# A change to a kernel

A Trainium2 kernel in Tile for eight cores. Each change is traced through the code before it is run; then its result is given, and at the end why.

## The inputs

From the reference program:

~~~python
D_MODEL = 2048
BATCH = 1
SEQ = 256
DEPTH = 1
D_MIX = D_MODEL
ATTN_HEADS = 8
HEAD_DIM = 128
D_ATTN = ATTN_HEADS * HEAD_DIM
SGU_GROUPS = 8
SGU_GROUP_DIM = (D_MIX - D_ATTN) // SGU_GROUPS
D_SGU = SGU_GROUPS * SGU_GROUP_DIM
D_IN = 3 * D_ATTN + 2 * D_SGU
MOBA_BLOCK = 256
MOBA_TOPK = 3
Q_CHUNK = 32
SGU_CHUNK = 128
D_FF = 5632
EPS = 1e-6
NEG_INF = -1e30
kernel_name = 'hymba_moba_sgu_macaron'
_drawn_inputs = setup_float32
def setup_float32(seed: int = 0) -> dict:
    key = jax.random.key(0)
    ks = jax.random.split(key, 20)
    n = lambda k, shape, s: jax.random.normal(k, shape, jnp.float32) * s
    gain = lambda k, shape: 1.0 + 0.05 * jax.random.normal(k, shape, jnp.float32)
    L = DEPTH
    return {
        'x': n(ks[0], (BATCH, SEQ, D_MODEL), 1.0),
        'ffn1_norm': gain(ks[1], (L, D_MODEL)),
        'ffn1_w_gate': n(ks[2], (L, D_MODEL, D_FF), D_MODEL ** -0.5),
        'ffn1_w_up': n(ks[3], (L, D_MODEL, D_FF), D_MODEL ** -0.5),
        'ffn1_w_down': n(ks[4], (L, D_FF, D_MODEL), D_FF ** -0.5),
        'mix_norm': gain(ks[5], (L, D_MODEL)),
        'w_in': n(ks[6], (L, D_MODEL, D_IN), D_MODEL ** -0.5),
        'q_norm': gain(ks[7], (L, HEAD_DIM)),
        'k_norm': gain(ks[8], (L, HEAD_DIM)),
        'sgu_ln_gain': gain(ks[9], (L, D_SGU)),
        'sgu_ln_bias': n(ks[10], (L, D_SGU), 0.02),
        'sgu_w_spatial': n(ks[11], (L, SGU_GROUPS, SGU_CHUNK, SGU_CHUNK), 0.5 * SGU_CHUNK ** -0.5),
        'sgu_b_spatial': 1.0 + 0.1 * jax.random.normal(ks[12], (L, SGU_GROUPS, SGU_CHUNK), jnp.float32),
        'attn_out_gain': gain(ks[13], (L, D_ATTN)),
        'sgu_out_gain': gain(ks[14], (L, D_SGU)),
        'w_out': n(ks[15], (L, D_MIX, D_MODEL), D_MIX ** -0.5),
        'ffn2_norm': gain(ks[16], (L, D_MODEL)),
        'ffn2_w_gate': n(ks[17], (L, D_MODEL, D_FF), D_MODEL ** -0.5),
        'ffn2_w_up': n(ks[18], (L, D_MODEL, D_FF), D_MODEL ** -0.5),
        'ffn2_w_down': n(ks[19], (L, D_FF, D_MODEL), D_FF ** -0.5),
    }
def setup_float32(seed=0):
    import zlib
    import numpy as np
    out = dict(_drawn_inputs(seed))
    spreads = {}
    factors = {'sgu_ln_gain': 7.062, 'sgu_ln_bias': 34.419, 'ffn2_norm': 3.972}
    for name, (base, spread) in spreads.items():
        noise = np.random.default_rng([zlib.crc32(name.encode()), seed]).standard_normal(out[name].shape)
        drawn = base * np.exp(spread * noise) if base else spread * noise
        out[name] = __import__('jax').numpy.asarray(drawn.astype(out[name].dtype))
    for name, factor in factors.items():
        out[name] = (out[name] * factor).astype(out[name].dtype)
    return out
def setup_inputs():
    return {k: jnp.asarray(v).astype(jnp.bfloat16) for k, v in setup_float32(0).items()}
~~~

## The kernel

This version passes the check below.

~~~python
import contextlib
from concourse import bass, mybir
F32 = mybir.dt.float32
BF16 = mybir.dt.bfloat16
ACT = mybir.ActivationFunctionType
ALU = mybir.AluOpType
AX = mybir.AxisListType
SH = ("core_a", "core_b", "hbm")
EPS = 1e-6
NEG = -1e30
D = 2048
FS = 704
CH = ((0, 256), (256, 512), (512, 704))
DEPTH = 5
def input_shard_spec():
    col = (None, None, SH)
    row = (None, SH, None)
    return {
        "ffn1_w_gate": col, "ffn1_w_up": col, "ffn1_w_down": row,
        "ffn2_w_gate": col, "ffn2_w_up": col, "ffn2_w_down": row,
        "sgu_ln_gain": (None, SH), "sgu_ln_bias": (None, SH),
        "sgu_w_spatial": (None, SH, None, None), "sgu_b_spatial": (None, SH, None),
        "attn_out_gain": (None, SH), "sgu_out_gain": (None, SH),
    }
def kernel(tc, ins, outs):
    nc = tc.nc
    out = outs[0]
    groups = [list(range(8))]
    v, s, g, t = nc.vector, nc.scalar, nc.gpsimd, nc.tensor
    with contextlib.ExitStack() as st:
        pool = st.enter_context(tc.sbuf_pool(name="const", bufs=1))
        wp = st.enter_context(tc.sbuf_pool(name="weights", bufs=1))
        work = st.enter_context(tc.sbuf_pool(name="work", bufs=2))
        sm = st.enter_context(tc.sbuf_pool(name="small", bufs=2))
        pb = st.enter_context(tc.psum_pool(name="pb", bufs=1))
        def bank(tag, shape=(128, 512)):
            return pb.tile(list(shape), F32, name=f"bk{tag}", tag=tag)
        ntb = [0]
        def tbank(tag=None):
            ntb[0] += 1
            return pb.tile([128, 4, 128], BF16, name="tb", tag=tag or ("T" if ntb[0] % 2 else "X"))
        E = mybir.EngineType
        st.enter_context(tc.manual_schedule(engines={E.PE, E.SP, E.Activation, E.DVE, E.Pool}))
        ident = pool.tile([128, 128], BF16, name="ident")
        v.memset(ident[:], 1.0)
        g.affine_select(out=ident[:], in_=ident[:], pattern=[[-1, 128]], compare_op=ALU.is_equal, fill=0.0, base=0, channel_multiplier=1)
        one = pool.tile([128, 512], BF16, name="one")
        v.memset(one[:], 1.0)
        mhalf = pool.tile([128, 2], F32, name="mhalf")
        v.memset(mhalf[:], -0.5)
        xs = [[pool.tile([128, 512], BF16, name=f"xs{h}{c}") for c in range(4)] for h in range(2)]
        xv = ins["x"][0].rearrange("(h p) (c f) -> p h c f", p=128, f=512)
        vec1 = pool.tile([16, 128], BF16, name="vec1")
        s.dma_start(out=vec1[:], in_=ins["ffn1_norm"][0].rearrange("(k p) -> k p", p=128))
        s.dma_start(out=xs[1][0][:], in_=xv[:, 1, 0])
        loads, hold = [], []
        def data_dep(d, on):
            tc.add_manual_dep(d.ins, on.ins.name,
                              mybir.DependencyInfo(mybir.DependencyClass.Sync, mybir.DependencyReason.DATA),
                              reason="load order")
        def ld(out_, in_, depth=DEPTH):
            d = nc.sync.dma_start(out=out_, in_=in_)
            while hold:
                data_dep(d, hold.pop())
            if len(loads) >= depth:
                data_dep(d, loads[-depth])
            loads.append(d)
        gu = [wp.tile([128, 2, FS], BF16, name=f"gu{k}") for k in range(16)]
        dn = [wp.tile([128, D], BF16, name=f"dn{k}") for k in range(6)]
        def load_gu(n, k):
            for j, u in enumerate(("gate", "up")):
                yield ld(gu[k][:, j], ins[f"{n}_w_{u}"][0, k * 128:(k + 1) * 128, :], 4 if n == "ffn2" and k < 3 else DEPTH)
        def load_dn(n, k, c):
            r = 128 if k < 5 else 64
            ld(dn[k][0:r, c * 1024:(c + 1) * 1024], ins[f"{n}_w_down"][0, k * 128:k * 128 + r, c * 1024:(c + 1) * 1024], 4)
        def load_ffn2():
            for k in range(16):
                yield from load_gu("ffn2", k)
            for c in range(2):
                for k in range(6):
                    yield load_dn("ffn2", k, c)
        ld(xs[0][0][:], xv[:, 0, 0])
        for k in range(16):
            list(load_gu("ffn1", k))
            if k in (1, 4, 8):
                for h in range(2):
                    ld(xs[h][(k + 2) // 3][:], xv[:, h, (k + 2) // 3])
        for k in range(6):
            for c in range(2):
                load_dn("ffn1", k, c)
        pid = nc.sync.partition_id()
        w1 = [wp.tile([128, 3, 4, 128], BF16, name=f"w1{k}") for k in range(4)]
        w2 = [wp.tile([128, 2, 4, 128], BF16, name=f"w2{k}") for k in range(4)]
        wiv = ins["w_in"][0].rearrange("(k p) (j c) -> p j k c", p=128, j=5)
        for k in range(4):
            for i, j in ((0, 0), (1, 1), (2, 4)):
                ld(w1[k][:, i], wiv[:, j, 4 * k:4 * k + 4, bass.ds(pid * 128, 128)], 4)
        for k in range(4):
            for i, j in ((0, 2), (1, 3)):
                ld(w2[k][:, i], wiv[:, j, 4 * k:4 * k + 4, bass.ds(pid * 128, 128)], 4)
        wo = [wp.tile([128, 4, 256], BF16, name=f"wo{i}") for i in range(4)]
        wov = ins["w_out"][0].rearrange("(k p) (j c) -> p j k c", p=128, j=2)
        for i in range(4):
            for j in range(2):
                ld(wo[i][:, :, j * 128:(j + 1) * 128], wov[:, j, 4 * i:4 * i + 4, bass.ds(pid * 128, 128)], 4)
        aT = [[pool.tile([128, 2, 128], BF16, name=f"aT{h}{i}") for i in range(3)] for h in range(2)]
        for h in range(2):
            v.memset(aT[h][2][64:128, 1], 0.0)
        v.memset(dn[5][64:128, :], 0.0)
        mask = pool.tile([128, 256], BF16, name="mask")
        v.memset(mask[:], 0.0)
        g.affine_select(out=mask[:], in_=mask[:], pattern=[[-1, 256]], compare_op=ALU.is_ge, fill=NEG, base=128, channel_multiplier=1)
        dm = pool.tile([128, 1], F32, name="dm")
        def table(func, after):
            s.activation(out=dm[:], in_=after, func=func)
        table(ACT.Silu, mhalf[:, 0:1])
        pw = bank("X")
        for _ in range(8):
            t.matmul(pw[:], lhsT=one[:, 0:128], rhs=one[:], start=True, stop=True)
        c1 = pool.tile([128, 16], F32, name="c1")
        p = tbank()
        t.transpose(out=p[:, 0, 0:16], in_=vec1[:], identity=ident[0:16, 0:16])
        v.tensor_copy(out=c1[:], in_=p[:, 0, 0:16])
        xT = [[pool.tile([128, 4, 128], BF16, name=f"xT{h}{c}", tag=f"xT{h}{c}") for c in range(4)] for h in range(2)]
        def x_t(h, c):
            p = tbank()
            for i in range(4):
                t.transpose(out=p[:, i], in_=xs[h][c][:, i * 128:(i + 1) * 128], identity=ident[:])
            v.tensor_tensor(out=xT[h][c][:], in0=p[:], in1=c1[:, 4 * c:4 * c + 4].unsqueeze(2).broadcast_to([128, 4, 128]), op=ALU.mult)
        def rsq(out_, in_, eps=EPS):
            v.tensor_scalar(out=out_, in0=in_, scalar1=eps, scalar2=None, op0=ALU.add)
            g.tensor_tensor(out=out_, in0=out_, in1=mhalf[:, 0:out_.shape[1]], op=ALU.pow)
        rs = {}
        xms = [pool.tile([128, 4], F32, name=f"xms{h}") for h in range(2)]
        def x_sq(h, c):
            junk = work.tile([128, 512], BF16, name="junk")
            s.activation(out=junk[:], in_=xs[h][c][:], func=ACT.Square, scale=D ** -0.5, accum_out=xms[h][:, c:c + 1])
        def x_stat(h):
            ms = sm.tile([128, 1], F32, name="ms")
            v.tensor_reduce(out=ms[:], in_=xms[h][:], axis=AX.X, op=ALU.add)
            rs[h] = sm.tile([128, 1], F32, name="rs0")
            rsq(rs[h][:], ms[:])
        def xt(name, shape):
            return [pool.tile(shape, BF16, name=f"{name}{h}") for h in range(2)]
        rs1, ag1, agm, ag2 = xt("rs1", [128, 8, 256]), xt("ag1", [128, 8, 258]), xt("agm", [128, 8, 260]), xt("ag2", [128, 8, 258])
        rs2, agf = ([pool.tile([128, 8, 128], BF16, name=f"{nm}{i}") for i in range(4)] for nm in ("rs2", "agf"))
        bufs = [b for l in (rs1, ag1, agm, ag2, rs2, agf) for b in l]
        cc = st.enter_context(tc.collective(replica_groups=groups, shared_outs=[b[:] for b in bufs], sems=16))
        nsem = [0]
        def xch(dst, src, **kw):
            sem = cc.sems[nsem[0]]
            nsem[0] += 1
            inc = cc.remote_dma_broadcast_einops(dst, src, remote_sem=sem, **kw)
            cc.wait_inc(sem, inc, acquire=[dst])
        def a2a(dst, src):
            xch(dst[:], src[:], rearrange="R p S f -> S p R f")
        def ag(dst, src):
            xch(dst[:], src[:], repeat="R p f -> S p R f")
        def take(it, n):
            last = None
            for _ in range(n):
                e = next(it, it)
                if e is it:
                    break
                last = e
            return last
        def gu_steps(h, lhs, banks):
            for k in range(16):
                for (c0, c1_), b in zip(CH, banks):
                    n = c1_ - c0
                    t.matmul(b[:, 0:2 * n], lhsT=lhs(k), rhs=gu[k][:, :, c0:c1_], start=(k == 0), stop=(k == 15))
                    yield
        def act_pre(h, banks, r):
            a = work.tile([128, FS], BF16, name="a")
            act = work.tile([128, FS], BF16, name="act")
            for (c0, c1_), b in zip(CH, banks):
                n = c1_ - c0
                s.activation(out=a[:, c0:c1_], in_=b[:, 0:n], func=ACT.Silu, scale=r[:])
                v.scalar_tensor_tensor(out=act[:, c0:c1_], in0=b[:, n:2 * n], scalar=r[:], in1=a[:, c0:c1_], op0=ALU.mult, op1=ALU.mult)
            return a, act
        def act_tr(h, act, tag=None):
            for i, (c0, c1_) in enumerate(CH):
                p = tbank(tag)
                t.transpose(out=p[:, 0], in_=act[:, c0:c0 + 128], identity=ident[:])
                m = c1_ - c0 - 128
                t.transpose(out=p[0:m, 1], in_=act[:, c0 + 128:c1_], identity=ident[:])
                if i == 0:
                    s.copy(out=aT[h][0][:], in_=p[:, 0:2])
                elif i == 1:
                    v.tensor_copy(out=aT[h][1][:], in_=p[:, 0:2])
                else:
                    s.copy(out=aT[h][2][:, 0], in_=p[:, 0])
                    s.copy(out=aT[h][2][0:64, 1], in_=p[0:64, 1])
                yield
        def ys_out(ys, n, b):
            o = ys[:, 4 * (n % 2):4 * (n % 2) + 4, (n // 2) * 128:(n // 2) * 128 + 128]
            i = b[:].rearrange("p (r f) -> p r f", r=4)
            if n % 2:
                return s.copy(out=o, in_=i)
            return v.tensor_copy(out=o, in_=i)
        def put_stat(dst, stat):
            v.tensor_copy(out=dst[:, 0:1], in_=stat)
            return v.tensor_tensor(out=dst[:, 1:2], in0=stat, in1=dst[:, 0:1], op=ALU.subtract)
        def gathered_rs(buf, n):
            ms = sm.tile([128, 1], F32, name="gms")
            v.tensor_reduce(out=ms[:], in_=buf[:, :, 256:258], axis=AX.XY, op=ALU.add)
            r = sm.tile([128, 1], F32, name=n)
            rsq(r[:], ms[:])
            return r, ms
        x1 = {}
        def x1_sum(h, tags):
            sq = [work.tile([128, 128], BF16, name=f"sq{j}") for j in range(2)]
            snd = work.tile([128, 258], BF16, name="snd1")
            for j in range(2):
                b = bank(tags[j], (128, 128))
                for r in range(8):
                    t.matmul(b[:], lhsT=rs1[h][:, r, j * 128:(j + 1) * 128], rhs=ident[:], start=(r == 0), stop=False)
                t.matmul(b[:], lhsT=xo2[:, h, j * 128:(j + 1) * 128], rhs=ident[:], start=False, stop=True)
                s.activation(out=sq[j][:], in_=b[:], func=ACT.Square, scale=0.5 * D ** -0.5)
                v.tensor_scalar(out=snd[:, j * 128:(j + 1) * 128], in0=b[:], scalar1=gm[:, j:j + 1], scalar2=None, op0=ALU.mult)
                yield sq, snd
        def x1_send(h, tag, sq, snd):
            b = bank(tag, (128, 1))
            for j in range(2):
                t.matmul(b[:], lhsT=sq[j][:], rhs=one[:, 0:1], start=(j == 0), stop=(j == 1))
            d = put_stat(snd[:, 256:258], b[:])
            ag(ag1[h], snd)
            return d
        def x1_keep(h, tag):
            b = bank(tag, (128, 256))
            for r in range(8):
                t.matmul(b[:], lhsT=ident[:], rhs=rs1[h][:, r], start=(r == 0), stop=False)
                yield
            t.matmul(b[:], lhsT=ident[:], rhs=xo2[:, h], start=False, stop=True)
            x1[h] = pool.tile([128, 256], F32, name=f"x1{h}", tag=f"xT{h}0")
            s.activation(out=x1[h][:], in_=b[:], func=ACT.Copy, scale=0.5)
            yield
        kT = [pool.tile([128, 128], BF16, name=f"kT{h}") for h in range(2)]
        vv = [pool.tile([128, 2, 128], BF16, name=f"vv{h}") for h in range(2)]
        def w_in(h, w, parts):
            ps = [bank(tag, (128, n, 128)) for _, n, tag in parts]
            for k in range(16):
                l = ag1[h][:, k % 8, (k // 8) * 128:(k // 8) * 128 + 128]
                for p, (j, n, _) in zip(ps, parts):
                    t.matmul(p[:], lhsT=l, rhs=w[k // 4][:, j:j + n, k % 4], start=(k == 0), stop=(k == 15))
                yield ps
        CG = 0.044715
        KG = (2 / 3.141592653589793) ** 0.5
        class Mix:
            def __init__(self, h, bs, bg, bo):
                self.h, self.n = h, h + 1
                self.bs, self.bo, self.bg = bs, bo, bg
                self.snd = work.tile([128, 260], BF16, name="msnd")
                self.nst = sm.tile([128, 2], F32, name="mst")
                self.jk = work.tile([128, 128], BF16, name="jk")
            def stat(self):
                h = self.h
                self.r, ms = gathered_rs(ag1[h], "rsm")
                self.em = sm.tile([128, 2], F32, name="em")
                for i, e in enumerate((EPS, 4 * EPS)):
                    v.tensor_scalar(out=self.em[:, i:i + 1], in0=ms[:], scalar1=EPS, scalar2=e, op0=ALU.add, op1=ALU.mult)
                self.rg = sm.tile([128, 1], F32, name="rg")
                v.tensor_scalar(out=self.rg[:], in0=self.r[:], scalar1=CG * KG, scalar2=None, op0=ALU.mult)
            def mask(self):
                n = self.n
                self.ps = bank(self.bs, (128, 256))
                t.matmul(self.ps[:, 0:128 * n], lhsT=ident[:], rhs=mask[:, 256 - 128 * n:256], start=True, stop=False)
            def qk(self, p, pg):
                self.pg = pg
                fs = []
                for j, nm in ((1, "fk"), (0, "fqr")):
                    ms2 = sm.tile([128, 1], F32, name="m" + nm)
                    s.activation(out=self.jk[:], in_=p[:, j], func=ACT.Square, scale=128 ** -0.5, accum_out=ms2[:])
                    f = sm.tile([128, 1], F32, name=nm)
                    v.tensor_scalar(out=f[:], in0=ms2[:], scalar1=self.em[:, 0:1], scalar2=None, op0=ALU.add)
                    g.tensor_tensor(out=f[:], in0=f[:], in1=mhalf[:, 0:1], op=ALU.pow)
                    fs.append(f)
                self.q = work.tile([128, 128], BF16, name="q")
                self.k = work.tile([128, 128], BF16, name="k")
                s.copy(out=self.q[:], in_=p[:, 0])
                v.tensor_scalar(out=self.k[:], in0=p[:, 1], scalar1=fs[0][:], scalar2=None, op0=ALU.mult)
                self.fr = fs[1]
            def fqs(self):
                self.fq = sm.tile([128, 2], F32, name="fq")
                for i, e in enumerate((128 ** -0.5, -(128 ** -0.5))):
                    v.tensor_scalar(out=self.fq[:, i:i + 1], in0=self.fr[:], scalar1=e, scalar2=None, op0=ALU.mult)
            def tq(self):
                self.pq = tbank("T")
                t.transpose(out=self.pq[:, 0], in_=self.q[:], identity=ident[:])
                self.qT = work.tile([128, 128], BF16, name="qT")
                v.tensor_scalar(out=self.qT[:], in0=self.pq[:, 0], scalar1=gqk[:], scalar2=None, op0=ALU.mult)
            def tk(self):
                pk = tbank("X")
                t.transpose(out=pk[:, 0], in_=self.k[:], identity=ident[:])
                s.copy(out=kT[self.h][:], in_=pk[:, 0])
            def score(self):
                n, ps = self.n, self.ps
                for j in range(n):
                    t.matmul(ps[:, j * 128:(j + 1) * 128], lhsT=self.qT[:], rhs=kT[j][:], start=False, stop=(j == n - 1))
            def smax(self):
                n, ps = self.n, self.ps
                mx = sm.tile([128, 1], F32, name="mx")
                v.tensor_reduce(out=mx[:], in_=ps[:, 0:128 * n], axis=AX.X, op=ALU.max)
                self.nm = sm.tile([128, 1], F32, name="nm")
                v.tensor_tensor(out=self.nm[:], in0=mx[:], in1=self.fq[:, 1:2], op=ALU.mult)
            def sexp(self):
                n, ps = self.n, self.ps
                self.pe = work.tile([128, 256], BF16, name="pe")
                self.sx = sm.tile([128, 1], F32, name="sumx")
                s.activation(out=self.pe[:, 0:128 * n], in_=ps[:, 0:128 * n], func=ACT.Exp, scale=self.fq[:, 0:1], bias=self.nm[:], accum_out=self.sx[:])
            def norm(self):
                n, sx = self.n, self.sx
                ri = sm.tile([128, 1], F32, name="ri")
                v.reciprocal(out=ri[:], in_=sx[:])
                v.tensor_scalar(out=self.pe[:, 0:128 * n], in0=self.pe[:, 0:128 * n], scalar1=ri[:], scalar2=None, op0=ALU.mult)
            def tp(self):
                n = self.n
                pp = tbank("T")
                for j in range(n):
                    t.transpose(out=pp[:, j], in_=self.pe[:, j * 128:(j + 1) * 128], identity=ident[:])
                self.pT = work.tile([128, 2, 128], BF16, name="pT")
                v.tensor_copy(out=self.pT[:, 0:n], in_=pp[:, 0:n])
            def gelu(self, p, nm, lin=None):
                z = work.tile([128, 128], F32, name=nm)
                s.activation(out=z[:], in_=p, func=ACT.Square, scale=self.r[:])
                yield z
                v.scalar_tensor_tensor(out=z[:], in0=z[:], scalar=1 / CG, in1=p, op0=ALU.add, op1=ALU.mult)
                yield z
                s.activation(out=z[:], in_=z[:], func=ACT.Tanh, scale=self.rg[:])
                yield z
                v.scalar_tensor_tensor(out=z[:], in0=z[:], scalar=1.0, in1=p if lin is None else lin, op0=ALU.add, op1=ALU.mult)
                yield z
            def gate1(self, n):
                if n:
                    if not hasattr(self, "zg"):
                        self.zg = self.gelu(self.pg[:, 0], "zg")
                    self.z = take(self.zg, n)
            def u1(self, n):
                if not hasattr(self, "zu"):
                    self.zu = self.gelu(self.p2[:, 1], "zu", vv[self.h][:, 1])
                self.uz = take(self.zu, n)
            def gate2(self):
                z = self.z
                bs = sm.tile([128, 6], F32, name="bs")
                v.bn_stats(out=bs[:], in_=z[:])
                self.mv = sm.tile([128, 2], F32, name="mv")
                v.bn_aggr(out=self.mv[:], in_=bs[:])
                self.rl = sm.tile([128, 1], F32, name="rl")
                v.tensor_tensor(out=self.rl[:], in0=self.mv[:, 1:2], in1=self.em[:, 1:2], op=ALU.add)
                g.tensor_tensor(out=self.rl[:], in0=self.rl[:], in1=mhalf[:, 0:1], op=ALU.pow)
            def gate3(self):
                t1 = work.tile([128, 128], F32, name="t1")
                v.scalar_tensor_tensor(out=t1[:], in0=self.z[:], scalar=self.mv[:, 0:1], in1=lng[:, 0], op0=ALU.subtract, op1=ALU.mult)
                self.t1 = t1
            def gate4(self):
                self.gn = work.tile([128, 128], BF16, name="gn")
                v.tensor_scalar(out=self.gn[:], in0=self.t1[:], scalar1=self.rl[:], scalar2=None, op0=ALU.mult)
            def spatial(self):
                pm = bank(self.bg, (128, 128))
                t.matmul(pm[:], lhsT=wsT[:], rhs=lng[:, 1], start=True, stop=False)
                t.matmul(pm[:], lhsT=wsT[:], rhs=self.gn[:], start=False, stop=True)
                self.pm = pm
            def val(self):
                s.activation(out=vv[self.h][:], in_=self.p2[:], func=ACT.Copy, scale=self.r[:])
            def u(self):
                self.sg = work.tile([128, 128], BF16, name="sg")
                v.scalar_tensor_tensor(out=self.sg[:], in0=self.pm[:], scalar=hb[:], in1=self.uz[:], op0=ALU.add, op1=ALU.mult)
            def pv(self):
                n = self.n
                pt, pf = bank(self.bo[0], (128, 128)), bank(self.bo[1], (128, 128))
                for j in range(n):
                    t.matmul(pt[:], lhsT=self.pT[:, j], rhs=vv[j][:, 0], start=(j == 0), stop=(j == n - 1))
                for j in range(n):
                    t.matmul(pf[:], lhsT=vv[j][:, 0], rhs=self.pT[:, j], start=(j == 0), stop=(j == n - 1))
                s.activation(out=self.jk[:], in_=pt[:], func=ACT.Square, scale=1 / 32.0, accum_out=self.nst[:, 0:1])
                v.tensor_scalar(out=self.snd[:, 0:128], in0=pf[:], scalar1=c2[:, 6:7], scalar2=None, op0=ALU.mult)
            def fin(self):
                pg = tbank("X")
                t.transpose(out=pg[:, 0], in_=self.sg[:], identity=ident[:])
                s.activation(out=self.jk[:], in_=self.sg[:], func=ACT.Square, scale=1 / 32.0, accum_out=self.nst[:, 1:2])
                snd = self.snd
                v.tensor_scalar(out=snd[:, 128:256], in0=pg[:, 0], scalar1=c2[:, 7:8], scalar2=None, op0=ALU.mult)
                v.tensor_copy(out=snd[:, 256:258], in_=self.nst[:])
                d = v.tensor_tensor(out=snd[:, 258:260], in0=self.nst[:], in1=snd[:, 256:258], op=ALU.subtract)
                ag(agm[self.h], snd)
                return d
        x2 = {}
        def w_out(h, tag):
            ms = sm.tile([128, 2], F32, name="wms")
            v.tensor_reduce(out=ms[:], in_=agm[h][:, :, 256:260].rearrange("p r (l a) -> p a r l", a=2), axis=AX.XY, op=ALU.add)
            r2 = sm.tile([128, 2], F32, name="wr")
            rsq(r2[:], ms[:])
            pa, ps = bank(tag[0], (128, 256)), bank(tag[1], (128, 256))
            for a, p in enumerate((pa, ps)):
                for r in range(8):
                    k = a * 8 + r
                    t.matmul(p[:], lhsT=agm[h][:, r, a * 128:(a + 1) * 128], rhs=wo[k // 4][:, k % 4], start=(r == 0), stop=(r == 7))
                    if k == 7:
                        tmp = work.tile([128, 256], F32, name="wtmp")
                        v.scalar_tensor_tensor(out=tmp[:], in0=pa[:], scalar=r2[:, 0:1], in1=x1[h][:], op0=ALU.mult, op1=ALU.add)
                    yield
            x2b = work.tile([128, 256], BF16, name="x2b")
            v.scalar_tensor_tensor(out=x2b[:], in0=ps[:], scalar=r2[:, 1:2], in1=tmp[:], op0=ALU.mult, op1=ALU.add)
            nst = sm.tile([128, 1], F32, name="nst")
            j2 = work.tile([128, 256], BF16, name="j2", tag="junk")
            s.activation(out=j2[:], in_=x2b[:], func=ACT.Square, scale=D ** -0.5, accum_out=nst[:])
            yield x2b, nst, tmp, ps, r2
        def x2_keep(h, x2b, nst, tmp, ps, r2):
            x2[h] = pool.tile([128, 256], F32, name=f"x2{h}", tag=f"xT{h}1")
            v.scalar_tensor_tensor(out=x2[h][:], in0=ps[:], scalar=r2[:, 1:2], in1=tmp[:], op0=ALU.mult, op1=ALU.add)
        def x2_send(h, x2b, nst, tmp, ps, r2):
            snd = work.tile([128, 258], BF16, name="snd")
            pn = tbank("T")
            for j in range(2):
                t.transpose(out=pn[:, j], in_=x2b[:, j * 128:(j + 1) * 128], identity=ident[:])
            v.tensor_tensor(out=snd[:, 0:256].rearrange("p (j f) -> p j f", j=2), in0=pn[:, 0:2],
                            in1=c2[:, 2:4].unsqueeze(2).broadcast_to([128, 2, 128]), op=ALU.mult)
            d = put_stat(snd[:, 256:258], nst[:])
            ag(ag2[h], snd)
            return d
        def down_g(h, rhs):
            b = bank(rhs[1])
            for k in range(6):
                t.matmul(b[:], lhsT=aT[h][k // 2][:, k % 2], rhs=rhs[0](dn[k]), start=(k == 0), stop=(k == 5))
                yield b
        def down_n(h, rhs):
            return take(down_g(h, rhs), 6)
        def warm(n, tag="X"):
            b = bank(tag)
            for _ in range(n):
                t.matmul(b[:], lhsT=one[:, 0:128], rhs=one[:], start=True, stop=True)
        bA = [bank(f"A{i}") for i in range(3)]
        bB = [bank(f"B{i}") for i in range(3)]
        sA = gu_steps(0, lambda k: xT[0][k // 4][:, k % 4], bA)
        sB = gu_steps(1, lambda k: xT[1][k // 4][:, k % 4], bB)
        x_t(0, 0)
        x_t(1, 0)
        for k in range(16):
            if k in (3, 7, 11):
                for h in range(2):
                    x_t(h, k // 4 + 1)
            take(sA, 3)
            if k in (1, 5, 9, 13):
                x_sq(0, k // 4)
                x_sq(1, k // 4)
            if k == 13:
                x_stat(0)
                x_stat(1)
            take(sB, 1 + k % 2)
        vec2 = pool.tile([9, 128], BF16, name="vec2")
        gpid = g.partition_id()
        for i, nm in enumerate(("mix_norm", "ffn2_norm")):
            g.dma_start(out=vec2[2 * i:2 * i + 2], in_=ins[nm][0].rearrange("(j c) -> j c", j=2)[:, bass.ds(gpid * 128, 128)])
        for i, nm in enumerate(("q_norm", "k_norm", "attn_out_gain", "sgu_out_gain")):
            g.dma_start(out=vec2[4 + i:5 + i], in_=ins[nm][0:1, :])
        g.dma_start(out=vec2[8:9], in_=ins["sgu_b_spatial"][0, 0:1, :])
        lng = pool.tile([128, 2, 128], BF16, name="lng")
        g.dma_start(out=lng[:, 0], in_=ins["sgu_ln_gain"][0:1, :].broadcast_to([128, 128]))
        g.dma_start(out=lng[:, 1], in_=ins["sgu_ln_bias"][0:1, :].broadcast_to([128, 128]))
        wsp = pool.tile([128, 128], BF16, name="wsp")
        g.dma_start(out=wsp[:], in_=ins["sgu_w_spatial"][0, 0])
        xo = pool.tile([128, 2, 256], BF16, name="xo")
        for j in range(2):
            g.dma_start(out=xo[:, :, j * 128:(j + 1) * 128],
                        in_=ins["x"][0].rearrange("(h p) (j c) -> p h j c", p=128, j=2)[:, :, j, bass.ds(gpid * 128, 128)])
        a, act = act_pre(0, bA, rs[0])
        take(sB, 4)
        for _ in act_tr(0, act):
            take(sB, 1)
        ysA = work.tile([128, 8, 256], BF16, name="ys", tag="ys")
        ysB = work.tile([128, 8, 256], BF16, name="ys", tag="ys")
        dA = [bank(tg) for tg in ("A0", "A1", "A2", "X")]
        for k in range(6):
            for n in range(4):
                t.matmul(dA[n][:], lhsT=aT[0][k // 2][:, k % 2], rhs=dn[k][:, n * 512:(n + 1) * 512], start=(k == 0), stop=(k == 5))
            if k == 4:
                c2 = pool.tile([128, 9], F32, name="c2")
                p = tbank("T")
                t.transpose(out=p[:, 0, 0:9], in_=vec2[:], identity=ident[0:9, 0:9])
                v.tensor_copy(out=c2[:], in_=p[:, 0, 0:9])
                g.affine_select(out=wsp[:], in_=wsp[:], pattern=[[-1, 128]], compare_op=ALU.is_ge, fill=0.0, base=0, channel_multiplier=1)
                wsT = pool.tile([128, 128], BF16, name="wsT")
                t.transpose(out=p[:, 1], in_=wsp[:], identity=ident[:])
                v.tensor_scalar(out=wsT[:], in0=p[:, 1], scalar1=0.5, scalar2=None, op0=ALU.mult)
                gqk = pool.tile([128, 1], F32, name="gqk")
                v.tensor_tensor(out=gqk[:], in0=c2[:, 4:5], in1=c2[:, 5:6], op=ALU.mult)
                hb = pool.tile([128, 1], F32, name="hb")
                v.tensor_scalar(out=hb[:], in0=c2[:, 8:9], scalar1=0.5, scalar2=None, op0=ALU.mult)
                gm = pool.tile([128, 2], F32, name="gm")
                v.tensor_scalar(out=gm[:], in0=c2[:, 0:2], scalar1=0.5, scalar2=None, op0=ALU.mult)
                xo2 = pool.tile([128, 2, 256], BF16, name="xo2")
                v.tensor_scalar(out=xo2[:], in0=xo[:], scalar1=2.0, scalar2=None, op0=ALU.mult)
            take(sB, 1 if k < 5 else 48)
        for n in range(4):
            ys_out(ysA, n, dA[n])
        a2a(rs1[0], ysA)
        a, act = act_pre(1, bB, rs[1])
        sq, snd = take(x1_sum(0, ("A0", "A1")), 2)
        kp = x1_keep(0, "A2")
        take(kp, 4)
        aB = act_tr(1, act, "T")
        take(aB, 1)
        x1_send(0, "A0", sq, snd)
        take(kp, 4)
        take(aB, 1)
        take(kp, 2)
        warm(1, "A1")
        take(aB, 2)
        table(ACT.Exp, a[:, FS - 1:FS])
        warm(1, "A1")
        def cols1(n):
            return lambda w: w[:, n * 512:(n + 1) * 512]
        mA, mB = Mix(0, "A0", "A1", ("A0", "A2")), Mix(1, "B0", "B1", ("B0", "B2"))
        ys_out(ysB, 0, down_n(1, (cols1(0), "B0")))
        mA.stat()
        pqk, pg = take(w_in(0, w1, ((0, 2, "A0"), (2, 1, "A1"))), 16)
        mA.qk(pqk, pg)
        mA.gate1(2)
        d1 = down_g(1, (cols1(1), "B1"))
        take(d1, 5)
        w = w_in(0, w2, ((0, 2, "A2"),))
        mA.tk()
        mA.tq()
        mA.fqs()
        mA.mask()
        mA.gate1(1)
        take(w, 4)
        mA.score()
        mA.smax()
        take(w, 4)
        mA.sexp()
        mA.gate1(1)
        mA.gate2()
        b1 = take(d1, 1)
        take(w, 4)
        mA.gate3()
        mA.norm()
        mA.p2, = take(w, 4)
        mA.u1(1)
        mA.gate4()
        d2 = down_g(1, (cols1(2), "B2"))
        take(d2, 1)
        mA.tp()
        mA.u1(1)
        mA.val()
        mA.spatial()
        take(d2, 2)
        mA.u1(2)
        mA.u()
        mA.pv()
        b2 = take(d2, 3)
        d3 = down_g(1, (cols1(3), "B0"))
        mA.fin()
        ys_out(ysB, 1, b1)
        ys_out(ysB, 2, b2)
        b3 = take(d3, 6)
        hold.append(ys_out(ysB, 3, b3))
        a2a(rs1[1], ysB)
        lf = load_ffn2()
        take(lf, 6)
        warm(2, "B0")
        wA = w_out(0, ("A1", "A2"))
        take(wA, 11)
        xs1 = x1_sum(1, ("B1", "B2"))
        sq, snd = take(xs1, 2)
        take(wA, 3)
        hold.append(x1_send(1, "B0", sq, snd))
        wA = take(wA, 3)
        hold.append(x2_send(0, *wA))
        take(lf, 19)
        x2_keep(0, *wA)
        kp = x1_keep(1, "B1")
        take(kp, 9)
        def l2(h):
            return lambda k: ag2[h][:, k % 8, (k // 8) * 128:(k // 8) * 128 + 128]
        rA, _ = gathered_rs(ag2[0], "rs2")
        bA = [bank(f"A{i}") for i in range(3)]
        sA = gu_steps(0, l2(0), bA)
        mB.stat()
        pqk, pg = take(w_in(1, w1, ((0, 2, "B0"), (2, 1, "B1"))), 16)
        mB.qk(pqk, pg)
        mB.gate1(2)
        w = w_in(1, w2, ((0, 2, "B2"),))
        take(w, 10)
        mB.tk()
        mB.tq()
        mB.fqs()
        mB.mask()
        mB.gate1(1)
        take(w, 2)
        mB.score()
        mB.smax()
        mB.p2, = take(w, 4)
        mB.sexp()
        mB.gate1(1)
        mB.gate2()
        mB.u1(2)
        mB.val()
        take(sA, 9)
        mB.gate3()
        mB.norm()
        mB.u1(1)
        mB.gate4()
        mB.tp()
        mB.u1(1)
        mB.spatial()
        take(sA, 2)
        mB.u()
        mB.pv()
        take(sA, 3)
        hold.append(mB.fin())
        take(lf, 7)
        table(ACT.Silu, mB.pe[:, 0:1])
        take(sA, 12)
        wB = take(w_out(1, ("B0", "B1")), 17)
        take(sA, 4)
        hold.append(x2_send(1, *wB))
        take(lf, 99)
        x2_keep(1, *wB)
        take(sA, 48)
        a, act = act_pre(0, bA, rA)
        aA = act_tr(0, act, "T")
        rB, _ = gathered_rs(ag2[1], "rs2")
        bB = [bank(f"B{i}") for i in range(3)]
        sB = gu_steps(1, l2(1), bB)
        take(sB, 6)
        for _ in range(3):
            take(aA, 1)
            take(sB, 2)
        ov = out[0].rearrange("(h p) (j r f) -> h j p r f", h=2, j=2, r=8)
        def rs_send(i, ys):
            xch(rs2[i][:], ys[:], rearrange="R p S f -> S p R f")
        def fin_sum(i, tag):
            b = bank(tag, (128, 128))
            for r in range(8):
                t.matmul(b[:], lhsT=ident[:], rhs=rs2[i][:, r], start=(r == 0), stop=(r == 7))
            x3 = work.tile([128, 128], BF16, name="x3")
            h, j = i // 2, i % 2
            v.scalar_tensor_tensor(out=x3[:], in0=b[:], scalar=0.5, in1=x2[h][:, j * 128:(j + 1) * 128], op0=ALU.mult, op1=ALU.add)
            xch(agf[i][:], x3[:], repeat="R p f -> S p R f")
            nc.sync.dma_start(out=ov[h, j], in_=agf[i][:])
        def piece():
            return work.tile([128, 8, 128], BF16, name="ysp", tag="ys")
        def put(ys, n, b, eng):
            o = ys[:, 4 * (n % 2):4 * (n % 2) + 4]
            i = b[:].rearrange("p (r f) -> p r f", r=4)
            (s.copy if eng else v.tensor_copy)(out=o, in_=i)
        take(sB, 12)
        ys = piece()
        put(ys, 0, down_n(0, (cols1(0), "A0")), 0)
        put(ys, 1, down_n(0, (cols1(1), "A1")), 1)
        rs_send(0, ys)
        take(sB, 12)
        ys1 = piece()
        put(ys1, 2, down_n(0, (cols1(2), "A2")), 0)
        take(sB, 48)
        a, act = act_pre(1, bB, rB)
        aB = act_tr(1, act, "T")
        d = down_g(0, (cols1(3), "X"))
        take(d, 5)
        take(aB, 1)
        b = take(d, 1)
        fin_sum(0, "A0")
        take(aB, 1)
        put(ys1, 3, b, 0)
        rs_send(1, ys1)
        take(aB, 2)
        ys = piece()
        put(ys, 0, down_n(1, (cols1(0), "B0")), 0)
        put(ys, 1, down_n(1, (cols1(1), "B1")), 1)
        rs_send(2, ys)
        ys = piece()
        fin_sum(1, "A0")
        put(ys, 2, down_n(1, (cols1(2), "B2")), 0)
        fin_sum(2, "A2")
        for q, tg in ((0, "A1"), (1, "X")):
            b = bank(tg, (128, 256))
            for k in range(6):
                t.matmul(b[:], lhsT=aT[1][k // 2][:, k % 2], rhs=dn[k][:, 1536 + q * 256:1792 + q * 256], start=(k == 0), stop=(k == 5))
            o = ys[:, 4 + 2 * q:6 + 2 * q]
            i = b[:].rearrange("p (r f) -> p r f", r=2)
            (v.tensor_copy if q else s.copy)(out=o, in_=i)
        rs_send(3, ys)
        fin_sum(3, "B0")
~~~

## The check

Each version is built for the chip and then run in the instruction-level simulator with its race detector on. The run must end, and the outputs must be finite and agree with the reference within bounds. A version can fail by a data race, a semaphore race, a deadlock, NaN or inf, wrong values, a read of memory that it has not written, or a refusal by the build. The simulator fills memory that was never written with NaN and refuses most reads of bytes that still belong to an earlier tile. Tile gives a tile its slot at its first write; tiles of one tag take their slots in the order in which the code first writes them, while other ready work may be reordered; a deadlock over slots is found when the kernel is built.

## Change 1, to the kernel above

~~~diff
--- before.py
+++ after.py
@@ -100,9 +100,10 @@
                 ld(w2[k][:, i], wiv[:, j, 4 * k:4 * k + 4, bass.ds(pid * 128, 128)], 4)
         wo = [wp.tile([128, 4, 256], BF16, name=f"wo{i}") for i in range(4)]
         wov = ins["w_out"][0].rearrange("(k p) (j c) -> p j k c", p=128, j=2)
-        for i in range(4):
-            for j in range(2):
-                ld(wo[i][:, :, j * 128:(j + 1) * 128], wov[:, j, 4 * i:4 * i + 4, bass.ds(pid * 128, 128)], 4)
+        def load_wo():
+            for i in range(4):
+                for j in range(2):
+                    yield ld(wo[i][:, :, j * 128:(j + 1) * 128], wov[:, j, 4 * i:4 * i + 4, bass.ds(pid * 128, 128)], 4)
         aT = [[pool.tile([128, 2, 128], BF16, name=f"aT{h}{i}") for i in range(3)] for h in range(2)]
         for h in range(2):
             v.memset(aT[h][2][64:128, 1], 0.0)
@@ -496,69 +497,59 @@
         a2a(rs1[0], ysA)
         a, act = act_pre(1, bB, rs[1])
         sq, snd = take(x1_sum(0, ("A0", "A1")), 2)
-        kp = x1_keep(0, "A2")
-        take(kp, 4)
         aB = act_tr(1, act, "T")
         take(aB, 1)
         x1_send(0, "A0", sq, snd)
-        take(kp, 4)
-        take(aB, 1)
-        take(kp, 2)
-        warm(1, "A1")
-        take(aB, 2)
+        take(aB, 3)
         table(ACT.Exp, a[:, FS - 1:FS])
-        warm(1, "A1")
+        kp = x1_keep(0, "B1")
         def cols1(n):
             return lambda w: w[:, n * 512:(n + 1) * 512]
         mA, mB = Mix(0, "A0", "A1", ("A0", "A2")), Mix(1, "B0", "B1", ("B0", "B2"))
         ys_out(ysB, 0, down_n(1, (cols1(0), "B0")))
+        ys_out(ysB, 1, down_n(1, (cols1(1), "B1")))
         mA.stat()
         pqk, pg = take(w_in(0, w1, ((0, 2, "A0"), (2, 1, "A1"))), 16)
         mA.qk(pqk, pg)
         mA.gate1(2)
-        d1 = down_g(1, (cols1(1), "B1"))
-        take(d1, 5)
+        ys_out(ysB, 2, down_n(1, (cols1(2), "B2")))
         w = w_in(0, w2, ((0, 2, "A2"),))
         mA.tk()
         mA.tq()
         mA.fqs()
         mA.mask()
         mA.gate1(1)
-        take(w, 4)
+        d3 = down_g(1, (cols1(3), "B0"))
+        take(d3, 3)
         mA.score()
         mA.smax()
-        take(w, 4)
+        b3 = take(d3, 3)
+        lw = load_wo()
+        take(lw, 2)
+        hold.append(ys_out(ysB, 3, b3))
+        a2a(rs1[1], ysB)
         mA.sexp()
         mA.gate1(1)
         mA.gate2()
-        b1 = take(d1, 1)
-        take(w, 4)
+        mA.p2, = take(w, 16)
         mA.gate3()
         mA.norm()
-        mA.p2, = take(w, 4)
         mA.u1(1)
         mA.gate4()
-        d2 = down_g(1, (cols1(2), "B2"))
-        take(d2, 1)
         mA.tp()
         mA.u1(1)
         mA.val()
         mA.spatial()
-        take(d2, 2)
+        take(kp, 3)
         mA.u1(2)
         mA.u()
         mA.pv()
-        b2 = take(d2, 3)
-        d3 = down_g(1, (cols1(3), "B0"))
+        take(kp, 3)
         mA.fin()
-        ys_out(ysB, 1, b1)
-        ys_out(ysB, 2, b2)
-        b3 = take(d3, 6)
-        hold.append(ys_out(ysB, 3, b3))
-        a2a(rs1[1], ysB)
+        take(kp, 4)
+        take(lw, 6)
         lf = load_ffn2()
         take(lf, 6)
-        warm(2, "B0")
         wA = w_out(0, ("A1", "A2"))
         take(wA, 11)
         xs1 = x1_sum(1, ("B1", "B2"))
~~~

### Trace

1. The hunks in order.
   - The eight `wo` loads become a generator `load_wo()`. It uses tiles wo0..wo3, the SP queue and the `loads`/`hold` lists.
   - `x1_keep(0)` moves from bank A2 before Mix A to bank B1, taken 3, 3 and 4 late in Mix A.
   - The `warm` calls on A1 (two) and B0 (one call, two matmuls) go.
   - The down pieces 1, 2, 3 (B1, B2, B0) move earlier and are copied out at once.
   - `a2a(rs1[1], ysB)` now precedes `mA.fin()`.
   - `w_in(0, w2)` on A2 is taken in one run of 16.
   - `take(lw, 2)` and `take(lw, 6)` place the wo loads.

2. Are all wo loads issued before their reads? `load_wo` yields once per load, 4*2 = 8, and 2+6 = 8 are taken. `ld` returns None, and `take` ends early only on `e is it`, so None does not stop it. The first reader is `w_out(0, ...)`, whose `take(wA, 11)` follows `take(lw, 6)`. The last matmul, k = 15, reads wo[3][:, 3], written by loads 7 and 8. Both halves j = 0 and 1 fill columns 0:128 and 128:256. Every byte is written before `wA` starts in program order, and Tile tracks the RAW.

3. Could the load chain deadlock? At `take(lw, 2)` `hold` is empty, since its first append is `hold.append(ys_out(ysB, 3, b3))` on the next line. Those two loads wait on `loads[-4]`, which are w2 loads already queued on SP. The first load of `take(lw, 6)` pops the hold and waits for the ACT copy of piece 3. That copy needs d3's six matmuls, which need aT[1] and dn, both written earlier. Nothing in that chain needs a later SP load. The rest wait four loads back. The ffn2 loads then find `hold` empty and depend only on earlier loads and earlier gu and dn reads.

4. Does `pid` still serve the late loads? `bass.ds(pid * 128, 128)` uses the value read by SP near the top; no printed line writes it again, and `load_wo` closes over `wo`, `wov` and `pid`, none rebound. The later loop variables `i`, `j`, `k` are not shared, since `load_wo` binds its own `i` and `j`.

5. PSUM slots on B0, B1 and B2, each one slot. bB[0..2] are last read by `act_pre(1, bB, rs[1])`. B0 then goes to piece 0, copied by DVE immediately; next d3, copied by ACT; next `x1_send(1, "B0")`. B1 goes to piece 1, copied by ACT immediately; then kp's first `next`, because `bank(tag)` sits inside the generator body; then `x1_sum(1, ("B1", "B2"))` after kp's ACT read. B2 goes to piece 2, copied by DVE, then x1_sum. Each new first write comes after every reader of the previous holder in program order, so no engine waits for its own later instruction.

6. A0, A1 and A2. A0: x1_sum, x1_send (read by `put_stat`), pqk, the mask/score bank, pt. The mask matmul follows `mA.qk`, which contains all reads of pqk; pt follows sexp. A1: x1_sum, pg, pm. pm's first write is in `spatial`, after the fourth gelu step `mA.gate1(1)` that last reads pg. A2: dA[2], p2, pf. pf is written in `pv`, after `mA.u1(2)` and `mA.val()`, the last reads of p2. With the A2 keep gone, p2 follows dA[2], read by `ys_out(ysA, 2, ...)`. `w_out` on A1 and A2 follows `mA.u()` and the snd write in `pv`.

7. T and X. X: dA[3], then tk, then fin; T: three act_tr tiles, tq, tp. The removed `warm` calls never touched either, as the warms here named A1 and B0. Order unchanged.

8. Does interleaving break an accumulation? The page on PSUM in the Trainium skill says a `first_mm` clears bits only in its own bank and quadrants. While the score group in A0 is open between mask and score, d3's three matmuls go to B0 and start there. While kp's B1 group is open, spatial, pv and fin write A1, A0, A2 and X. No second group starts in an open bank.

9. Is kp complete before x1[0] is read? The generator yields 8 times in the loop and once after the ACT copy: 9. The takes of 3+3+4 = 10 run it out. `x1[0]` is first used at k == 7 in `w_out(0)`, after the last take. Its slot xT00 holds 4*128*2 = 1024 bytes, x1 needs 256*4 = 1024, and xT[0][0]'s last reads were in ffn1's first half. Late reads of rs1[0] are safe because only one `a2a` ever writes it; xo2 is also never rewritten.

10. Is the exchanged data ready at `a2a(rs1[1], ysB)`? Pieces 0, 1, 2 and 3 are copied by then: n = 0, 2 by DVE, n = 1, 3 by ACT. They fill rows 4*(n%2).. and columns (n//2)*128.., the whole [8, 256]. Formerly pieces 1 to 3 were copied just before the send; all four still precede it.

11. Semaphores: `xch` takes `cc.sems` by counter. Two rs1, two ag1, two agm, two ag2, four rs2 and four agf make 16, matching `sems=16`. rs1[1] now takes index 2 and agm[0] index 3, identically on all cores since the code is the same, so no semaphore is shared. How the collective helper places its waits is not printed; every core sends rs1[1] without needing a later message, so no cycle between cores shows.

12. Engine order within Mix A. ACT: piece 3 copy, sexp, gate tanh was earlier, then Square of p2. PE: score, d3's remainder, 16 w2 matmuls, tp, spatial, three kp, pv. tp waits for norm on DVE, which waits for sexp, which waits for score: all earlier. `u1` step four reads `vv[0][:, 1]` after `val` writes it; `self.uz` is set before `u`. `mA.p2, = take(w, 16)` unpacks a one-element list. No removed block carried an explicit wait, and the warms produced values nobody read.

13. The arithmetic is unchanged, only order and banks differ, and no operand form is new. The riskiest new access is kp's write to bank B1 between spatial and pv; it is closed by `ys_out(ysB, 1, ...)` reading the earlier B1 tile at once and by the tenth take finishing kp before x1_sum claims B1. No fault was met in any step, so the forecast is that the version passes, with the unprinted collective helper as the remaining uncertainty.

Verdict before the run: it passes the check (chance of passing: 88 in 100).

### Result

The version passed the check.

## Why change 1 passed

A near version deadlocked:

~~~text
concourse.bass_interp.DeadlockException: Deadlock detected!
Tile tb_805 (needed by I-806, InstMatmult from kernel.py::380) is waiting for a slot of tag 'X' of pool 'pb' (bufs=1); all of that tag's slots are held by bkX_788.
If the tiles on a line above must be live at the same time, raise bufs= for their tag or give some of them another tag.
Core 0, ins I-808, InstTensorScalarPtr from kernel.py::383 deadlocked waiting for instruction I-806, InstMatmult from kernel.py::380 to complete in instruction I-808
Core 0, ins I-809, InstTensorCopy from kernel.py::384 deadlocked waiting for instruction I-808, InstTensorScalarPtr from kernel.py::383 to start in instruction I-809
[cut]
~~~

From that version to this one:

~~~diff
--- before.py
+++ after.py
@@ -503,5 +503,5 @@
         take(aB, 3)
         table(ACT.Exp, a[:, FS - 1:FS])
-        kp = x1_keep(0, "X")
+        kp = x1_keep(0, "B1")
         def cols1(n):
             return lambda w: w[:, n * 512:(n + 1) * 512]
~~~

The easiest place to break was the bank lent to `x1_keep(0, ...)`. Its accumulation is left open over `take(kp, 3)`, `take(kp, 3)` and `take(kp, 4)`, with `mA.u()`, `mA.pv()` and `mA.fin()` in between. Its tile keeps the one slot of its tag until the final `s.activation` reads it, so no other tile of that tag may be first written inside that span.

With "B1" none is. The earlier B1 tile is emptied by `ys_out(ysB, 1, ...)` before kp starts, the Mix A calls use A0, A1, A2, T and X, and B1 is next wanted by `x1_sum(1, ("B1", "B2"))` after the tenth take.

The near version differs only in `kp = x1_keep(0, "X")`. There `mA.fin()` calls `tbank("X")` while kp is open. Its transpose needs the slot held by `bkX_788`, yet the activation that would release it needs kp's remaining matmuls, which come later in program order, and `tc.manual_schedule` keeps them behind that transpose on PE. The message shows this: `tb_805`, needed by the matmult I-806, waits for tag 'X', and the tensor_scalar I-808 and the copy I-809 wait behind it, matching `fin`'s transpose, its scaled copy and the `nst` copy. The deciding rules, one slot per tag with bufs=1 and each engine's order fixed by `manual_schedule`, come from the code and the message.

On a chip. No chip run of this version is shown, and a pass in the simulator leaves that open.

The trace in hindsight. The forecast was right. Steps 5, 6, 7 and 9 decided it: B1's previous tile is read before kp, Mix A uses other tags, and ten takes finish kp's nine yields. Three steps have slips that leave the result unchanged. Step 3 says that the ffn2 loads find `hold` empty; that is true of the six in `take(lf, 6)`, but some later ones pop the holds of `x1_send`, `x2_send` and `mB.fin()`, which the change leaves alone. Step 6 counts `mA.u1(2)` among the last reads of p2; it reads `z` and `vv[0][:, 1]`, and p2 is last read by the second `mA.u1(1)` and by `mA.val()`, still before `pv`. Step 8 lists spatial among the writes made while kp's group is open; `mA.spatial()` comes before the first `take(kp, 3)`, so only pv and fin write there, to A0, A2 and X. Step 12 is right about the Tanh: it is the third gelu step, in the `mA.gate1(1)` before d3, so it precedes sexp, and the step after sexp is gelu's fourth, on DVE. Step 10's "Formerly pieces 1 to 3 were copied just before the send" holds. Step 7 tested X without asking whether kp could have used it; the near run shows it could not. Step 11 left the collective helper open; the declared wait holds no engine, and the pass settles that doubt for the simulator.

To carry over. When a generator holding an open PSUM accumulation is spread across other work under `manual_schedule` and its tag has one slot, check that no tile of its tag is first written between its first matmul and its final read, including inside helper methods such as `fin`.
